# A change to a kernel

A Trainium2 kernel in raw Bass. Each change is traced through the code before it is run; then its result is given, and at the end why.

## The inputs

From the reference program:

~~~python
D_MODEL = 1024
BATCH = 1
SEQ = 1024
DEPTH = 1
CHUNK = 64
LEFT_CHUNKS = 8
BAND = LEFT_CHUNKS + 1
CONV_WIDTH = D_MODEL // 2
CONV_GROUP = 64
CONV_GROUPS = CONV_WIDTH // CONV_GROUP
CONV_K = 3
HEAD_DIM = 64
N_HEADS = (D_MODEL - CONV_WIDTH) // HEAD_DIM
ATTN_WIDTH = N_HEADS * HEAD_DIM
MIX_WIDTH = CONV_WIDTH + ATTN_WIDTH
IN_COLS = 3 * CONV_WIDTH + 3 * ATTN_WIDTH
REL_CLIP = 128
REL_TABLE = (CHUNK - 1) + REL_CLIP + 1
D_FF = 4 * D_MODEL
EPS = 1e-6
NEG_INF = -1e30
kernel_name = "hybrid_conv_chunkattn_block"
_drawn_inputs = setup_inputs
def setup_inputs(seed: int = 0) -> dict:
    key = jax.random.key(seed)
    ks = jax.random.split(key, 16)
    f32 = jnp.float32
    nrm = lambda k, shp, sc: jax.random.normal(k, shp, f32) * sc
    gain = lambda k, shp: 1.0 + 0.01 * jax.random.normal(k, shp, f32)
    return {
        "x": jax.random.normal(ks[0], (BATCH, SEQ, D_MODEL), f32),
        "norm_mix_g": gain(ks[1], (DEPTH, D_MODEL)),
        "w_in": nrm(ks[2], (DEPTH, D_MODEL, IN_COLS), D_MODEL ** -0.5),
        "conv_w": nrm(ks[3], (DEPTH, CONV_K, CONV_WIDTH), CONV_K ** -0.5),
        "conv_b": nrm(ks[4], (DEPTH, CONV_WIDTH), 0.01),
        "q_norm_g": gain(ks[5], (DEPTH, HEAD_DIM)),
        "k_norm_g": gain(ks[6], (DEPTH, HEAD_DIM)),
        "rel_bias": nrm(ks[7], (DEPTH, N_HEADS, REL_TABLE), 0.1),
        "conv_out_g": gain(ks[8], (DEPTH, CONV_WIDTH)),
        "attn_out_g": gain(ks[9], (DEPTH, ATTN_WIDTH)),
        "w_out": nrm(ks[10], (DEPTH, MIX_WIDTH, D_MODEL), MIX_WIDTH ** -0.5),
        "norm_mlp_g": gain(ks[11], (DEPTH, D_MODEL)),
        "w_mlp_in": nrm(ks[12], (DEPTH, D_MODEL, D_FF), D_MODEL ** -0.5),
        "w_mlp_out": nrm(ks[13], (DEPTH, D_FF, D_MODEL), D_FF ** -0.5),
    }
def setup_inputs(seed=0):
    import zlib
    import numpy as np
    out = dict(_drawn_inputs(seed))
    spreads = {}
    factors = {'norm_mix_g': 3.826,
     'conv_b': 64.0,
     'q_norm_g': 8.0,
     'k_norm_g': 8.0,
     'conv_out_g': 58.037,
     'attn_out_g': 56.689,
     'norm_mlp_g': 36.648,
     'rel_bias': 5.814}
    for name, (base, spread) in spreads.items():
        noise = np.random.default_rng([zlib.crc32(name.encode()), seed]).standard_normal(out[name].shape)
        drawn = base * np.exp(spread * noise) if base else spread * noise
        out[name] = __import__('jax').numpy.asarray(drawn.astype(out[name].dtype))
    for name, factor in factors.items():
        out[name] = (out[name] * factor).astype(out[name].dtype)
    return out
~~~

## The kernel

This version passes the check below. Parts that the changes do not touch are left out, as marked.

~~~python
import concourse.bass as bass
from concourse import mybir
from contextlib import ExitStack
F32 = mybir.dt.float32
F32R = mybir.dt.float32r
ALU = mybir.AluOpType
ACT = mybir.ActivationFunctionType
AX = mybir.AxisListType
P = 128
SEQ = 1024
DM = 1024
FF = 4 * DM
CHUNK = 64
LEFT = 8
CW = DM // 2
# ... lines 16 to 21 left out
NT = SEQ // P
KD = DM // P
HALF = 512
NH2 = SEQ // HALF
NPAIR = CW // P
PAIR = P // HD
MAXB = LEFT * CHUNK // P + 1
BANDW = MAXB * P
UNITS = NT * PAIR
# ... lines 31 to 35 left out
PASSES = ((0, 0), (0, 1), (1, 0))
HI, LO = 0, 1
CBASE = {"q": 3 * CW, "k": 4 * CW, "v": 5 * CW, "C": CW, "H": 2 * CW, "B": 0}
ORDER = ("q", "k", "v", "C", "H", "B")
NW = len(ORDER)
NSLOT = 3
def build(nc, x, norm_mix_g, w_in, conv_w, conv_b, q_norm_g, k_norm_g, rel_bias,
          conv_out_g, attn_out_g, w_out, norm_mlp_g, w_mlp_in, w_mlp_out, out):
    ctx = ExitStack()
    with ctx:
        BASE = 16512
        KB = 1024
        RA, RB, RC, RD, RE = (BASE + KB * o for o in (0, 64, 96, 128, 192))
        def plan(at):
            cur = [at]
# ... lines 51 to 58 left out
        actT = nc.alloc_sbuf_tensor_at("actT", [P, 2, KD, SEQ], F32R, offset=RA)
        xin = nc.alloc_sbuf_tensor_at("xin", [P, NT, DM], F32, offset=RB)
        ymix = nc.alloc_sbuf_tensor_at("ymix", [P, NT, KD, P], F32, offset=RB)
        put, top = plan(RB)
        w1 = put("w1", [P, 2, 2, KD, P], F32R)
# ... lines 64 to 78 left out
        wo = nc.alloc_sbuf_tensor_at("wo", [P, KD, 2, DM], F32R, offset=RD)
# ... lines 80 to 82 left out
        wsl = put("wsl", [P, NSLOT, 2, KD, P], F32R)
# ... lines 84 to 93 left out
        woraw = nc.alloc_sbuf_tensor_at("woraw", [P, 2 * KD, SEQ], F32, offset=RA)
# ... lines 95 to 98 left out
        raw = put("raw", [P, 2, KD * P], F32)
# ... lines 100 to 102 left out
        prm_all = put("prm_all", [P, 6, NPAIR], F32)
# ... lines 104 to 109 left out
        negm = put("negm", [P, UNITS], F32)
        esum = put("esum", [P, UNITS], F32)
# ... lines 112 to 116 left out
        def col(t):
            c = (t + NT // 2) % NT * P
            return slice(c, c + P)
        W0, W1_, W2_, CB, CG, AG = range(6)
        PJ = ctx.enter_context(nc.psum_tensor("PJ", [P, 2, HALF], F32))
        SC = ctx.enter_context(nc.psum_tensor("SC", [P, 2 * HALF], F32))
        PT = ctx.enter_context(nc.psum_tensor("PT", [P, 2 * HALF], F32))
        OB = ctx.enter_context(nc.psum_tensor("OB", [P, HALF], F32))
        SS = ctx.enter_context(nc.psum_tensor("SS", [P, HALF], F32))
        UP, UQ = OB[:, 0:2 * P].rearrange("p (b c) -> p b c", b=2), OB[:, 2 * P:4 * P]
        MM2BANK = [SC[:, 0:HALF], SC[:, HALF:2 * HALF], PT[:, 0:HALF], PT[:, HALF:2 * HALF], OB[:, :], SS[:, :]]
# ... lines 128 to 132 left out
        ssx_done sdx_done rsx_done xs_done tr_done xhi_done xlo_done junk_done
        whi_done w_ready proj_done ones_done vt_done sc_done pt_done pv_done us_done uq_done oq_done ot_done
# ... lines 135 to 137 left out
        wohi_done wo_ready ymhi_done ym_ready mix_done hadd_done
        mm1_done mm2_done relu_done hsq_done hhi_done hlo_done acc_done
        """.split()
        s = {n: ctx.enter_context(nc.semaphore(n)) for n in names}
        PRIMED = 3
# ... lines 143 to 147 left out
        wor_in = [ctx.enter_context(nc.semaphore(f"wor_in{i}")) for i in range(KD)]
# ... lines 149 to 154 left out
        N_B = NPAIR * NW
        RAW_B = N_B // 2
        G = 2 * NW
# ... lines 158 to 161 left out
        def _(sp):
            def load_in(it, w, more=0):
                cols = bass.ds(it * P + (CBASE[ORDER[w]] + more * P), P)
                sp.dma_start(raw_k[:, w % 2], w_in_t[:, :, cols]).then_inc(raw_in[w % 2], 16)
# ... lines 166 to 171 left out
            for i, g in enumerate((q_norm_g, k_norm_g)):
# ... lines 173 to 181 left out
            with sp.Fori(1, NPAIR) as nxt:
# ... lines 183 to 185 left out
            for w in range(2, NW):
                sp.wait_ge(s["w_ready"], (NPAIR - 1) * NW + w - 1)
                load_in(NPAIR - 1, w)
            sp.wait_ge(s["proj_done"], PRIMED + (NPAIR - 1) * G + 9)
            for k in range(KD):
# ... lines 191 to 218 left out
        def _(pool):
# ... lines 220 to 223 left out
            with pool.Fori(0, NPAIR) as it:
                for w in range(NW):
                    sl = w % NSLOT
                    pool.wait_ge(raw_in[w % 2], it * (NW // 2 * 16) + 16 * (w // 2 + 1))
                    wait_alone(pool, s["proj_done"], it * G + (PRIMED + (w + 1 if w >= NSLOT else w - 2)))
                    nc.gpsimd.tensor_copy(wsl[:, sl, HI], raw_k[:, w % 2]).then_inc(s["whi_done"], 1)
                    pool.wait_ge(s["whi_done"], it * NW + (w + 1))
                    nc.gpsimd.tensor_tensor(wsl[:, sl, LO], raw_k[:, w % 2], wsl[:, sl, HI].bitcast(F32),
                                            ALU.subtract).then_inc(s["w_ready"], 1)
            pool.wait_ge(s["tr_done"], NT + NT // 2)
            with pool.Fori(0, NFB) as b:
                for j, (kind, f) in enumerate(D_ORDER):
                    pool.wait_ge(raw_in[j % 2], b * (ND // 2 * 16) + 16 * (RAW_B + j // 2 + 1))
                    if kind == "w1":
                        wait_alone(pool, s["mm1_done"], b * (2 * FT) + (PRIMED + 2 * f - 2))
                        hi, lo, src = w1[:, f % 2, HI], w1[:, f % 2, LO], raw_k[:, j % 2]
                    else:
                        wait_alone(pool, s["mm2_done"], b * (2 * NT) + 1)
                        hi, lo, src = w2[:, HI, f], w2[:, LO, f], raw[:, j % 2, :]
                    nc.gpsimd.tensor_copy(hi, src).then_inc(s["whi_done"], 1)
                    pool.wait_ge(s["whi_done"], b * ND + (N_B + j + 1))
                    nc.gpsimd.tensor_tensor(lo, src, hi.bitcast(F32), ALU.subtract).then_inc(s["w_ready"], 1)
        GROUPS = (("q", 0), ("k", 0), ("v", 0), ("q", 1), ("k", 1), ("v", 1),
                  ("C", 0), ("H", 0), ("B", 0), ("C", 1), ("H", 1), ("B", 1))
        QKGROUP = (0, 1, 3, 4)
        TURN = (-1, 0, 2, 3, 4, 6)
        OTURN = (5, 9)
        LAST_OTURN = 7
# ... lines 252 to 258 stand in the diff
            return n % 2 if n < 4 else 2
        def keys(u):
            return min(u // 2 + 1, MAXB)
        def score_at(u):
            return P if keys(u) == MAXB else 0
        @block.scalar
        def _(act):
            act.sem_inc(s["ss_read"], 2)
            act.dma_start(rb[:, :], rel_bias[0]).then_inc(s["rel_in"], 16)
            act.wait_ge(s["masks_ok"], 3)
            act.activation(osd[:, 0:1], eps[:, 0:1], ACT.Sqrt).then_inc(s["act_warm"], 1)
            def x_stats(t):
                act.wait_ge(x_in[t], 16)
                if t:
                    act.wait_ge(s["ssx_done"], t)
                act.activation(junk[:, :], xin[:, t, :], ACT.Square, accum_out=ssx[:, t:t + 1]).then_inc(s["ssx_done"], 1)
# ... lines 275 to 277 left out
            def x_hi(t):
                act.wait_ge(s["tr_done"], t + 1)
                act.activation(actT[:, HI, :, t * P:(t + 1) * P],
                               (SC, PT)[t % 2][:, :].rearrange("p (k c) -> p k c", c=P), ACT.Copy).then_inc(s["xhi_done"], 1)
# ... lines 282 to 288 left out
            def take(it, n):
# ... lines 290 to 292 left out
                act.wait_ge(s["proj_done"], it * G + (PRIMED + g + 1))
                act.activation(zs[:, n % 2], PJ[:, g % 2], ACT.Copy).then_inc(s["zs_done"], 1)
                squares(it, n, PJ[:, g % 2])
            def deviation(it, n):
                act.wait_ge(s["ones_done"], it * 6 + (n + 1))
                act.activation(sq[:, zbuf(n)], SS[:, :], ACT.Sqrt, bias=eps[:, 0:1], scale=1.0 / HD).then_inc(s["ss_read"], 1)
            def qk_hi(it, n):
                act.wait_ge(s["zn_done"], it * 4 + (n + 1))
                act.activation((qT, kT)[n % 2][:, HI, half(n // 2)], zs[:, n % 2], ACT.Copy).then_inc(s["hi_done"], 1)
            def v_copy(it, n):
                g = 2 + 3 * n
                act.wait_ge(s["proj_done"], it * G + (PRIMED + g + 1))
                act.activation(vT[:, :], PJ[:, g % 2], ACT.Copy).then_inc(s["vcopy_done"], 1)
            def v_hi(it, n):
                act.wait_ge(s["vt_done"], it * 2 + (n + 1))
                act.activation(V[:, 4 * n:4 * n + 4, :, HI],
                               PT[:, HALF:SEQ].rearrange("p (t a d) -> p t a d", t=4, a=PAIR), ACT.Copy
                               ).then_inc(s["vhi_done"], 1)
            def c_copy(it, n):
                g = 6 + 3 * n
                act.wait_ge(s["proj_done"], it * G + (PRIMED + g + 1))
                if n:
                    act.wait_ge(s["u_done"], it * 2 + 1)
                act.activation(cs[:, :], PJ[:, g % 2], ACT.Copy).then_inc(s["cs_done"], 1)
            def exps(it, u):
                L = P * keys(u)
                act.wait_ge(s["sm_done"], it * UNITS + (u + 1))
                act.activation(prob[:, u % 2, 0:L], prob[:, u % 2, 0:L], ACT.Exp, bias=negm[:, u:u + 1], scale=-1.0,
                               accum_out=esum[:, u:u + 1]).then_inc(s["exp_done"], 1)
            def pt_hi(it, u):
                L = P * keys(u)
                act.wait_ge(s["pt_done"], it * UNITS + (u + 1))
                act.activation(pT[:, HI, 0:L], PT[:, 0:L], ACT.Copy).then_inc(s["pthi_done"], 1)
# ... lines 326 to 328 left out
            def o_store(it, g):
                act.wait_ge(s["ot_done"], it * 2 + (g + 1))
                act.activation(ymix[:, 4 * g:4 * g + 4, bass.ds(it + NPAIR, 1), :].rearrange("p t o c -> p t (o c)"),
                               SS[:, :].rearrange("p (t c) -> p t c", c=P), ACT.Copy,
# ... lines 333 to 343 left out
            def ym_hi(t):
                act.activation(actT[:, HI, :, col(t)], ymix[:, t], ACT.Copy).then_inc(s["ymhi_done"], 1)
            def wo_hi(k):
                act.wait_ge(wor_in[k], 16)
                act.activation(wo[:, k, HI, :].rearrange("p (a c) -> p a c", a=2), woraw[:, 2 * k:2 * k + 2, 0:HALF], ACT.Copy
                               ).then_inc(s["wohi_done"], 1)
            def iteration(it, last):
                exps(it, 0)
                for u in range(UNITS):
                    if u + 1 < UNITS:
# ... lines 354 to 357 left out
                    if u == 1:
                        deviation(it, 2)
# ... lines 360 to 362 left out
                        qk_hi(it, 2)
                        v_copy(it, 1)
                    if u == 4:
                        deviation(it, 3)
                        v_hi(it, 1)
                    if u == 5:
                        c_copy(it, 0)
                    if u == 6:
                        qk_hi(it, 3)
                    if u == 9:
                        act.wait_ge(s["y_done"], it * 2 + 1)
                        squares(it, 4, zs[:, 2])
                    if u == 10:
                        o_dev(it, 0)
                        c_copy(it, 1)
                    if u == 11:
# ... lines 379 to 391 stand in the diff
                    bias_load(it + 1)
                    qk_hi(it + 1, 0)
                    deviation(it + 1, 1)
                    o_dev(it, 1)
                    v_copy(it + 1, 0)
                    qk_hi(it + 1, 1)
# ... lines 398 to 409 stand in the diff
                    wo_hi(4)
                    o_store(it, 1)
                    act.wait_ge(s["znc_done"], 2 * NPAIR)
# ... lines 413 to 419 stand in the diff
            x_hi(NT - 2)
            x_hi(NT - 1)
            take(0, 1)
            deviation(0, 0)
            qk_hi(0, 0)
            deviation(0, 1)
            v_copy(0, 0)
            act.wait_ge(s["skew_out"], 16)
            bias_load(0)
            v_hi(0, 0)
            qk_hi(0, 1)
            with act.Fori(0, NPAIR - 1) as it:
                iteration(it, False)
            iteration(NPAIR - 1, True)
# ... lines 434 to 440 stand in the diff
                act.activation(ymix[:, t].rearrange("p k c -> p (k c)"), h[:, t, :], ACT.Square,
                               accum_out=ssx[:, t:t + 1]).then_inc(s["ssx_done"], 1)
                act.wait_ge(s["ssx_done"], NT + t + 1)
                act.activation(sdx[:, t:t + 1], ssx[:, t:t + 1], ACT.Sqrt, bias=eps[:, 0:1],
                               scale=1.0 / DM).then_inc(s["sdx_done"], 1)
                if t + 2 < NT:
                    ym_hi(t + 2)
                if t >= 1:
                    hn_hi(t - 1)
            hn_hi(NT - 1)
            with act.Fori(0, NFB) as b:
                def h_relu(g):
                    act.wait_ge(s["mm1_done"], b * (2 * FT) + (PRIMED + g + 1))
                    act.activation(relu[:, g % 2], PJ[:, g % 2], ACT.Relu).then_inc(s["relu_done"], 1)
                def h_hi(g):
                    act.wait_ge(s["hsq_done"], b * (2 * FT) + (g + 1))
                    act.activation(hid[:, HI, g // 2, half(1 - g % 2)], hsq[:, g % 2], ACT.Copy
# ... lines 458 to 462 left out
        def _(dve):
            vec = nc.vector
            vec.memset(eps[:, :], EPS).then_inc(s["masks_ok"], 1)
            vec.memset(bias[0:HD, :, BANDW - CHUNK:BANDW], NEG).then_inc(s["masks_ok"], 1)
            vec.memset(bias[HD:P, :, 0:CHUNK], NEG).then_inc(s["masks_ok"], 1)
            vec.memset(ones[:, :].bitcast(F32), 0.0).then_inc(s["mask_set"], 1)
            dve.wait_ge(s["mask_set"], 1)
            vec.memset(ones[0:HD, 0:HD].bitcast(F32), 1.0).then_inc(s["mask_set"], 1)
            vec.memset(ones[HD:P, HD:P].bitcast(F32), 1.0).then_inc(s["mask_set"], 1)
            flat = BANDW - CLIP
            dve.wait_ge(s["rel_in"], 16)
            vec.tensor_copy(rev[:, 0:flat], rb[:, NTAB - 1:NTAB].broadcast_to([NHEAD, flat])).then_inc(s["rev_built"], 1)
            vec.tensor_copy(rev[:, flat:flat + NTAB - 1], rb[:, NTAB - 2::-1]).then_inc(s["rev_built"], 1)
            vec.tensor_copy(rev[:, flat + NTAB - 1:REVW],
                            rb[:, 0:1].broadcast_to([NHEAD, REVW - flat - NTAB + 1])).then_inc(s["rev_built"], 1)
            def x_scale(t):
                dve.wait_ge(s["sdx_done"], t + 1)
                vec.reciprocal(rsx[:, t:t + 1], sdx[:, t:t + 1]).then_inc(s["rsx_done"], 1)
# ... lines 481 to 488 stand in the diff
                x_scale(t)
                if t >= 2:
                    dve.wait_ge(s["xhi_done"], t - 1)
                    lo_part(t - 2, slice((t - 2) * P, (t - 1) * P))
            def squares_lo(it, n):
                dve.wait_ge(s["sqh_done"], it * 6 + (n + 1))
                vec.tensor_tensor(sql[:, n % 2], sq[:, zbuf(n)], sqh[:, n % 2].bitcast(F32), ALU.subtract
                                  ).then_inc(s["sql_done"], 1)
            def inverse(it, n, part=None, extra=0):
                b = zbuf(n)
                c = slice(0, HALF) if part is None else slice(part * (HALF // 2), (part + 1) * (HALF // 2))
                if part != 1:
                    dve.wait_ge(s["ss_read"], it * 8 + (TURN[n] + 3 + extra))
                op = vec.reciprocal(sq[:, b, c], sq[:, b, c])
                if part != 0:
                    op.then_inc(s["rs_done" if n < 4 else "rsc_done"], 1)
# ... lines 505 to 508 left out
            def qk_lo(it, n):
                dst = (qT, kT)[n % 2]
                dve.wait_ge(s["hi_done"], it * 4 + (n + 1))
                vec.tensor_tensor(dst[:, LO, half(n // 2)], zs[:, n % 2], dst[:, HI, half(n // 2)].bitcast(F32),
                                  ALU.subtract).then_inc(s["qklo_done"], 1)
            def conv_gate(it, n):
                g = 7 + 3 * n
                dve.wait_ge(s["proj_done"], it * G + (PRIMED + g + 1))
                dve.wait_ge(s["cs_done"], it * 2 + (n + 1))
                dve.wait_ge(s["halo_done"], it * 2 + (n + 1))
                vec.tensor_tensor(ub[:, 2:HALF + 2], PJ[:, g % 2], cs[:, :], ALU.mult).then_inc(s["u_done"], 1)
            def conv_tap(it, n, i):
                z = zs[:, 2]
                if i == 0:
# ... lines 523 to 526 left out
                    vec.tensor_scalar(z, ub[:, 2:HALF + 2], prm[:, W2_:W2_ + 1], prm[:, CB:CB + 1], ALU.mult, ALU.add
                                      ).then_inc(s["t1_done"], 1)
                if i == 1:
                    dve.wait_ge(s["t1_done"], it * 2 + (n + 1))
                    vec.scalar_tensor_tensor(z, ub[:, 1:HALF + 1], prm[:, W1_:W1_ + 1], z, ALU.mult, ALU.add
                                             ).then_inc(s["t2_done"], 1)
                if i == 2:
                    dve.wait_ge(s["t2_done"], it * 2 + (n + 1))
                    vec.scalar_tensor_tensor(z, ub[:, 0:HALF], prm[:, W0:W0 + 1], z, ALU.mult, ALU.add
# ... lines 536 to 539 left out
            def conv_out(it, n):
                g = 8 + 3 * n
                dve.wait_ge(s["proj_done"], it * G + (PRIMED + g + 1))
                vec.tensor_tensor(zs[:, 2], PJ[:, g % 2], zs[:, 2], ALU.mult).then_inc(s["y_done"], 1)
            def conv_scale(it, n):
                dve.wait_ge(s["rsc_done"], it * 2 + (n + 1))
                vec.scalar_tensor_tensor(ymix[:, 4 * n:4 * n + 4, bass.ds(it, 1), :].rearrange("p t o c -> p t (o c)"),
                                         zs[:, 2].rearrange("p (t c) -> p t c", c=P), prm[:, CG:CG + 1],
                                         sq[:, 2].rearrange("p (t c) -> p t c", c=P), ALU.mult, ALU.mult
                                         ).then_inc(s["znc_done"], 1)
            def v_lo(it, n):
                dve.wait_ge(s["vhi_done"], it * 2 + (n + 1))
                t = slice(4 * n, 4 * n + 4)
                vec.tensor_tensor(V[:, t, :, LO], PT[:, HALF:SEQ].rearrange("p (t a d) -> p t a d", t=4, a=PAIR),
                                  V[:, t, :, HI].bitcast(F32), ALU.subtract).then_inc(s["vlo_done"], 1)
            def scores(it, u):
                L = P * keys(u)
                wait_alone(dve, s["sc_done"], it * UNITS + (u + 1))
                c0 = score_at(u)
                vec.tensor_tensor_reduce(out=prob[:, u % 2, 0:L], in0=SC[:, c0:c0 + L], in1=bias[:, u % 2, BANDW - L:BANDW],
                                         scale=-1.0, scalar=3.0e38, op0=ALU.add, op1=ALU.min,
                                         accum_out=negm[:, u:u + 1]).then_inc(s["sm_done"], 1)
            def pt_lo(it, u):
                L = P * keys(u)
                dve.wait_ge(s["pthi_done"], it * UNITS + (u + 1))
                vec.tensor_tensor(pT[:, LO, 0:L], PT[:, 0:L], pT[:, HI, 0:L].bitcast(F32), ALU.subtract
                                  ).then_inc(s["ptlo_done"], 1)
            def u_sum(it, u):
                dve.wait_ge(s["pv_done"], it * UNITS + (u + 1))
                if u >= 2:
                    dve.wait_ge(s["uq_done"], it * UNITS + (u - 1))
                vec.tensor_reduce(uT[:, u % 2], UP.rearrange("p b c -> p c b"), AX.X, ALU.add
                                  ).then_inc(s["us_done"], 1)
            og = on[:, :, :].rearrange("p g (u d) -> p g u d", d=HD)
            def o_sum(it, j):
                dve.wait_ge(s["uq_done"], it * UNITS + 2 * (j + 1))
                vec.tensor_reduce(og[:, j // 4, 2 * (j % 4):2 * (j % 4) + 2], UQ.rearrange("p (u a d) -> p u d a", u=2, a=2),
                                  AX.X, ALU.add).then_inc(s["oq_done"], 1)
            def per_unit(a):
                return a[:, :].rearrange("p (u o) -> p u o", o=1).broadcast_to([P, 8, HD])
            def o_scale(it, g):
                dve.wait_ge(s["exp_done"], it * UNITS + 8 * (g + 1))
                vec.reciprocal(orl[:, :], esum[:, 8 * g:8 * g + 8]).then_inc(s["rl_done"], 1)
                dve.wait_ge(s["rl_done"], it * 2 + (g + 1))
                dve.wait_ge(s["oq_done"], it * (UNITS // 2) + 4 * (g + 1))
                vec.tensor_tensor(og[:, g], og[:, g], per_unit(orl), ALU.mult).then_inc(s["osc_done"], 1)
                dve.wait_ge(s["osc_done"], it * 2 + (g + 1))
                vec.tensor_tensor(osq[:, :], on[:, g], on[:, g], ALU.mult).then_inc(s["osq_done"], 1)
                dve.wait_ge(s["osq_done"], it * 2 + (g + 1))
                vec.tensor_reduce(oss[:, :], osq[:, :].rearrange("p (u d) -> p u d", d=HD), AX.X, ALU.add
                                  ).then_inc(s["oss_done"], 1)
            def o_norm(it, g):
                dve.wait_ge(s["osd_done"], it * 2 + (g + 1))
                vec.reciprocal(ors[:, :], osd[:, :]).then_inc(s["ors_done"], 1)
                dve.wait_ge(s["ors_done"], it * 2 + (g + 1))
                vec.tensor_tensor(og[:, g], og[:, g], per_unit(ors), ALU.mult).then_inc(s["on_done"], 1)
            def ym_lo(t):
                dve.wait_ge(s["ymhi_done"], t + 1)
                vec.tensor_tensor(actT[:, LO, :, col(t)], ymix[:, t], actT[:, HI, :, col(t)].bitcast(F32), ALU.subtract
                                  ).then_inc(s["ym_ready"], 1)
            def wo_lo(k):
                dve.wait_ge(s["wohi_done"], k + 1)
                vec.tensor_tensor(wo[:, k, LO, :].rearrange("p (a c) -> p a c", a=2), woraw[:, 2 * k:2 * k + 2, 0:HALF],
# ... lines 603 to 609 stand in the diff
                    inverse(it, 2, 0)
                if at == "2a":
                    inverse(it, 2, 1)
                if at == "2b":
                    qk_scale(it, 2)
                    squares_lo(it, 3)
                if at == "3b":
                    qk_lo(it, 2)
                if at == "4b":
                    inverse(it, 3, 0)
                if at == "5a":
                    inverse(it, 3, 1)
                if at == "5b":
                    qk_scale(it, 3)
                    v_lo(it, 1)
                if at == "6b":
                    qk_lo(it, 3)
                if at == "7a":
                    conv_gate(it, 0)
                if at == "7b":
                    conv_tap(it, 0, 0)
                    conv_tap(it, 0, 1)
                if at == "8a":
                    conv_tap(it, 0, 2)
                if at == "9a":
                    conv_out(it, 0)
                if at == "9b":
                    o_scale(it, 0)
                if at == "10a":
                    squares_lo(it, 4)
                if at == "10b":
                    o_norm(it, 0)
                if at == "11b":
                    inverse(it, 4, 0)
                if at == "12a":
# ... lines 645 to 667 stand in the diff
                vec.memset(ub[:, 0:2], 0.0).then_inc(s["halo_done"], 1)
                dve.wait_ge(s["bias_in"], it * 64 + 64)
                scores(it, 0)
                for u in range(UNITS):
                    if u % 2 and u >= 3:
                        o_sum(it, (u - 3) // 2)
                    if u + 1 < UNITS:
                        scores(it, u + 1)
                    if u >= 1:
                        u_sum(it, u - 1)
                    extras(it, f"{u}a", last)
                    pt_lo(it, u)
                    extras(it, f"{u}b", last)
                if not last:
                    inverse(it + 1, 0, 0)
                    u_sum(it, UNITS - 1)
                    squares_lo(it + 1, 1)
                    inverse(it + 1, 0, 1)
                    qk_scale(it + 1, 0)
                    o_sum(it, UNITS // 2 - 1)
                    o_scale(it, 1)
                    inverse(it + 1, 1)
                    qk_scale(it + 1, 1)
                    qk_lo(it + 1, 0)
                    o_norm(it, 1)
                    qk_lo(it + 1, 1)
# ... lines 694 to 713 stand in the diff
                dve.wait_ge(s["xhi_done"], t + 1)
                lo_part(t, slice(t * P, (t + 1) * P))
# ... lines 716 to 723 stand in the diff
            qk_lo(0, 0)
            v_lo(0, 0)
            qk_lo(0, 1)
            with dve.Fori(0, NPAIR - 1) as it:
                iteration(it, False)
            iteration(NPAIR - 1, True)
            for t in range(NT):
                dve.wait_ge(xr_in[t], 16)
                for a in range(2):
                    if t == NT - 1 and a == 1:
# ... lines 734 to 740 stand in the diff
                    dve.wait_ge(s["g_again"], 16)
                dve.wait_ge(s["sdx_done"], NT + t + 1)
                vec.reciprocal(rsx[:, t:t + 1], sdx[:, t:t + 1]).then_inc(s["rsx_done"], 1)
                dve.wait_ge(s["rsx_done"], NT + t + 1)
                vec.scalar_tensor_tensor(ymix[:, t].rearrange("p k c -> p (k c)"), h[:, t, :], rsx[:, t:t + 1], gB[:, :],
# ... lines 746 to 754 stand in the diff
                    vec.scalar_tensor_tensor(hsq[:, g % 2], PJ[:, g % 2], 0.0, relu[:, g % 2], ALU.max, ALU.mult
                                             ).then_inc(s["hsq_done"], 1)
                def h_lo(g):
                    dve.wait_ge(s["hhi_done"], b * (2 * FT) + (g + 1))
                    c = half(1 - g % 2)
                    vec.tensor_tensor(hid[:, LO, g // 2, c], hsq[:, g % 2], hid[:, HI, g // 2, c].bitcast(F32),
                                      ALU.subtract).then_inc(s["hlo_done"], 1)
                for g in range(2 * FT):
                    h_square(g)
                    h_lo(g)
                for m in range(2 * NT):
                    t, a = m // 2, m % 2
                    dve.wait_ge(s["mm2_done"], b * (2 * NT) + (m + 2))
                    vec.tensor_tensor(h[:, t, half(a)], MM2BANK[2 * (t % 3) + a], h[:, t, half(a)], ALU.add
                                      ).then_inc(s["acc_done"], 1)
        @block.tensor
        def _(pe):
            mm = nc.tensor.matmul
            pe.sem_inc(s["proj_done"], PRIMED)
            pe.sem_inc(s["mm1_done"], PRIMED)
            pe.wait_ge(s["consts"], 2)
            def x_transpose(t):
# ... lines 777 to 779 left out
                bank = (SC, PT)[t % 2]
                for k in range(KD):
                    last = nc.tensor.transpose(bank[:, k * P:(k + 1) * P], xin[:, t, k * P:(k + 1) * P], ident[:, :])
                last.then_inc(s["tr_done"], 1)
            def group_product(it, g, r, first=False):
                kind, hf = GROUPS[g]
                w, k, (a, b) = ORDER.index(kind), r // 3, PASSES[r % 3]
                if r == 0:
                    if hf == 0:
# ... lines 789 to 798 left out
                last = mm(PJ[:, g % 2], wsl[:, w % NSLOT, a, k], actT[:, b, k, half(hf)],
                          start=(r == 0), stop=(r == 3 * KD - 1))
                if r == 3 * KD - 1:
                    last.then_inc(s["proj_done"], 1)
            def sum_squares(it, n, extra=0):
                pe.wait_ge(s["sql_done"], it * 6 + (n + 1))
                pe.wait_ge(s["ss_read"], it * 8 + (TURN[n] + 2 + extra))
                mm(SS[:, :], ones[:, :], sqh[:, n % 2], start=True, stop=False)
                mm(SS[:, :], ones[:, :], sql[:, n % 2], start=False, stop=True).then_inc(s["ones_done"], 1)
            def score(it, u):
# ... lines 809 to 813 left out
                if u:
                    pe.wait_ge(s["sm_done"], it * UNITS + u)
                at = score_at(u)
                k0 = (t - nb + 1) * P - at
                for c0, c1 in ((at, min(HALF, at + nb * P)), (HALF, at + nb * P)):
                    if c0 < c1:
                        for n, (a, b) in enumerate(PASSES):
                            last = mm(SC[:, c0:c1], qT[hp, a, t * P:(t + 1) * P], kT[hp, b, k0 + c0:k0 + c1],
                                      start=(n == 0), stop=(n == 2))
                last.then_inc(s["sc_done"], 1)
            def prob_transpose(it, u):
                pe.wait_ge(s["exp_done"], it * UNITS + (u + 1))
                if u == 8:
                    pe.wait_ge(s["vlo_done"], it * 2 + 2)
                if u:
                    pe.wait_ge(s["ptlo_done"], it * UNITS + u)
                for j in range(keys(u)):
                    last = nc.tensor.transpose(PT[:, j * P:(j + 1) * P], prob[:, u % 2, j * P:(j + 1) * P], ident[:, :])
                last.then_inc(s["pt_done"], 1)
            def prob_v(it, u):
                t, hh = u // 2, u % 2
                nb = keys(u)
                pe.wait_ge(s["ptlo_done"], it * UNITS + (u + 1))
                if u == 0:
                    pe.wait_ge(s["vlo_done"], it * 2 + 1)
                if u % 2 == 0 and u:
                    pe.wait_ge(s["oq_done"], it * (UNITS // 2) + u // 2)
                for j in range(nb):
                    last = mm(UP,
                              V[:, t - nb + 1 + j, hh].rearrange("p a d -> p (a d)"), pT[:, :, j * P:(j + 1) * P],
                              start=(j == 0), stop=(j == nb - 1))
                last.then_inc(s["pv_done"], 1)
            def u_transpose(it, u):
                pe.wait_ge(s["us_done"], it * UNITS + (u + 1))
                nc.tensor.transpose(UQ[:, u % 2 * P:(u % 2 + 1) * P], uT[:, u % 2], ident[:, :]).then_inc(s["uq_done"], 1)
            def o_transpose(it, g, turn):
                pe.wait_ge(s["on_done"], it * 2 + (g + 1))
                pe.wait_ge(s["ss_read"], it * 8 + (turn + 2))
# ... lines 852 to 857 stand in the diff
                    last = nc.tensor.transpose(PT[:, HALF + t * P:HALF + (t + 1) * P], vT[:, t * P:(t + 1) * P], ident[:, :])
                last.then_inc(s["vt_done"], 1)
            def iteration(it, last):
                n = 0
                def fill(count):
                    nonlocal n
                    for m in range(n, n + count):
                        g = NLEAD + m // (3 * KD)
                        group_product(it + g // G, g % G, m % (3 * KD))
                    n += count
                def extras(at):
                    if at == "1a":
                        sum_squares(it, 2)
                    if at == "4a":
                        sum_squares(it, 3)
                    if at == "4b":
                        v_transpose(it, 1)
                    if at == "10b":
# ... lines 876 to 885 stand in the diff
                    if u >= 2:
                        u_transpose(it, u - 2)
                    if u + 1 < UNITS:
                        score(it, u + 1)
                    fill(count // 2)
                    extras(f"{u}a")
                    if u >= 1:
                        prob_v(it, u - 1)
                    prob_transpose(it, u)
                    fill(count - count // 2)
                    extras(f"{u}b")
                if not last:
                    rest = REST + 4 * 3 * KD - n
                    fill(rest - 54)
                    u_transpose(it, UNITS - 2)
                    prob_v(it, UNITS - 1)
                    fill(6)
                    u_transpose(it, UNITS - 1)
                    fill(12)
                    sum_squares(it + 1, 1)
                    fill(18)
                    v_transpose(it + 1, 0)
                    fill(12)
                    o_transpose(it, 1, OTURN[1])
# ... lines 910 to 917 stand in the diff
            pe.wait_ge(s["xlo_done"], 4)
            for g in (0, 1):
                for r in range(3 * KD):
                    if r in (8, 16):
                        x_transpose(4 + 2 * g + r // 16)
                    group_product(0, g, r, first=True)
                if g:
                    sum_squares(0, 0, 1)
            for r in range(3 * KD):
                group_product(0, 2, r)
            sum_squares(0, 1, 1)
            pe.wait_ge(s["xlo_done"], NT)
            for r in range(3 * KD):
                group_product(0, 3, r)
                if r == 10:
                    v_transpose(0, 0)
# ... lines 934 to 968 stand in the diff
            with pe.Fori(0, NFB) as b:
                for g in range(2 * FT):
                    f = g // 2
                    if g % 2 == 0:
                        pe.wait_ge(s["w_ready"], b * ND + (N_B + D_ORDER.index(("w1", f)) + 1))
                    if g >= 2:
                        pe.wait_ge(s["hsq_done"], b * (2 * FT) + (g - 1))
                    for k in range(KD):
                        for n, (x0, x1) in enumerate(PASSES):
                            last = mm(PJ[:, g % 2], w1[:, f % 2, x0, k], actT[:, x1, k, half(1 - g % 2)],
                                      start=(k == 0 and n == 0), stop=(k == KD - 1 and n == 2))
                    last.then_inc(s["mm1_done"], 1)
                def mm2(t, a, f):
                    for n, (x0, x1) in enumerate(PASSES):
                        last = mm(MM2BANK[2 * (t % 3) + a], hid[:, x0, f, col(t)], w2[:, x1, f, half(a)],
                                  start=(f == 0 and n == 0), stop=(f == FT - 1 and n == 2))
                    if f == FT - 1:
                        last.then_inc(s["mm2_done"], 1)
# ... lines 987 to 1016 left out
~~~

## The check

Each version is built for the chip and then run in the instruction-level simulator with its race detector on. The run must end, and the outputs must be finite and agree with the reference within bounds. A version can fail by a data race, a semaphore race, a deadlock, NaN or inf, wrong values, a read of memory that it has not written, or a refusal by the build. The simulator fills memory that was never written with NaN and refuses most reads of bytes that still belong to an earlier tile. The race detector takes semaphore waits and drains, with what follows from them, as order. Queue order serves between TensorE's matmuls and transposes, except in the row-tile case below; on another engine it does not order a compute instruction's write after an earlier compute instruction's read, whatever the distance. It also counts as data races, when nothing orders them, two engines on one PSUM bank and 32-partition quadrant, reads included; two matmuls from different row tiles of one tiling mode into one bank and quadrant; and two Pool instructions in which different Q7 cores both read or both write the same 16 partitions, the cores being counted from each operand's start partition. A wait on an engine's compute instruction covers its earlier compute instructions. Most reads of SBUF or PSUM bytes last written under another tensor's name are refused, padding included.

## Change 1, to the kernel above

~~~diff
--- before.py
+++ after.py
@@ -252,7 +252,7 @@
         NLEAD = 4
         REST = (G - NLEAD) * 3 * KD
         FILL = (15,) * 12 + (12,) * 4
-        FILL_LAST = (13,) * 14 + (10, 0)
+        FILL_LAST = (14,) * 13 + (10, 0, 0)
         def half(n):
             return slice(n * HALF, (n + 1) * HALF)
         def zbuf(n):
@@ -379,13 +379,17 @@
                         deviation(it, 4)
                     if u == 12:
                         o_store(it, 0)
-                    if u == (14 if last else 13):
+                    if u == 13:
                         act.wait_ge(s["y_done"], it * 2 + 2)
                         squares(it, 5, zs[:, 2])
                     if u == 14 and not last:
                         take(it + 1, 0)
-                    if u == 15 and not last:
+                    if u == 15:
                         deviation(it, 5)
+                    if u == 14 and last:
+                        act.wait_ge(s["proj_done"], PRIMED + NPAIR * G)
+                        ym_hi(0)
+                        wo_hi(0)
                 if not last:
                     deviation(it + 1, 0)
                     take(it + 1, 1)
@@ -398,12 +402,9 @@
                     v_hi(it + 1, 0)
                     o_store(it, 1)
                 else:
-                    act.wait_ge(s["proj_done"], PRIMED + NPAIR * G)
-                    ym_hi(0)
-                    wo_hi(0)
+                    ym_hi(1)
                     wo_hi(1)
                     wo_hi(2)
-                    deviation(it, 5)
                     act.wait_ge(s["pv_done"], NPAIR * UNITS)
                     wo_hi(3)
                     o_dev(it, 1)
@@ -413,7 +414,6 @@
                     act.activation(osd[:, 0:1], eps[:, 0:1], ACT.Copy).then_inc(s["mix_done"], 1)
                     for k in range(5, KD):
                         wo_hi(k)
-                    ym_hi(1)
             act.wait_ge(s["rev_out"], 16)
             act.dma_start(skewd, bass.AP(revd.tensor, VARY, [[REVW, NHEAD], [0, P], [1, SKEW]])).then_inc(s["skew_out"], 16)
             take(0, 0)
@@ -434,7 +434,7 @@
             def hn_hi(t):
                 act.wait_ge(s["tr_done"], NT + t + 1)
                 act.activation(actT[:, HI, :, col(t)],
-                               (SC, PT)[t % 2][:, :].rearrange("p (k c) -> p k c", c=P), ACT.Copy).then_inc(s["xhi_done"], 1)
+                               (PT, SC)[t % 2][:, :].rearrange("p (k c) -> p k c", c=P), ACT.Copy).then_inc(s["xhi_done"], 1)
             for t in range(NT):
                 act.wait_ge(s["hadd_done"], 2 * t + 2)
                 act.wait_ge(s["ym_ready"], t + 1)
@@ -481,8 +481,8 @@
                 dve.wait_ge(s["rsx_done"], t + 1)
                 vec.scalar_tensor_tensor(xin[:, t, :], xin[:, t, :], rsx[:, t:t + 1], gB[:, :],
                                          ALU.mult, ALU.mult).then_inc(s["xs_done"], 1)
-            def lo_part(t, cols):
-                vec.tensor_tensor(actT[:, LO, :, cols], (SC, PT)[t % 2][:, :].rearrange("p (k c) -> p k c", c=P),
+            def lo_part(t, cols, banks=(SC, PT)):
+                vec.tensor_tensor(actT[:, LO, :, cols], banks[t % 2][:, :].rearrange("p (k c) -> p k c", c=P),
                                   actT[:, HI, :, cols].bitcast(F32), ALU.subtract).then_inc(s["xlo_done"], 1)
             dve.wait_ge(s["g_in"], 16)
             for t in range(NT):
@@ -603,7 +603,6 @@
                                   wo[:, k, HI, :].rearrange("p (a c) -> p a c", a=2).bitcast(F32), ALU.subtract
                                   ).then_inc(s["wo_ready"], 1)
             def extras(it, at, last):
-                gate1, tap1, tap23, out1, lo5 = ("12b", "13a", "13b", "14b", "15a") if last else ("11b", "12b", "13a", "13b", "14a")
                 if at == "0b":
                     squares_lo(it, 2)
                 if at == "1b":
@@ -645,23 +644,27 @@
                     inverse(it, 4, 1)
                 if at == "12b":
                     conv_scale(it, 0)
-                if at == gate1:
+                if at == "11b":
                     conv_gate(it, 1)
-                if at == tap1:
+                if at == "12b":
                     conv_tap(it, 1, 0)
-                if at == tap23:
+                if at == "13a":
                     conv_tap(it, 1, 1)
                     conv_tap(it, 1, 2)
-                if at == out1:
+                if at == "13b":
                     conv_out(it, 1)
-                if at == lo5:
+                if at == "14a":
                     squares_lo(it, 5)
-                if not last:
-                    if at == "15a":
+                if at == "14b" and last:
+                    ym_lo(0)
+                if at == "15a":
+                    if last:
+                        wo_lo(0)
+                    else:
                         squares_lo(it + 1, 0)
-                    if at == "15b":
-                        inverse(it, 5)
-                        conv_scale(it, 1)
+                if at == "15b":
+                    inverse(it, 5)
+                    conv_scale(it, 1)
             def iteration(it, last):
                 dve.wait_ge(s["ss_read"], it * 8 + 4)
                 vec.tensor_copy(prm[:, :], prm_all[:, :, bass.ds(it, 1)].rearrange("p a o -> p (a o)")).then_inc(s["prm_ready"], 1)
@@ -694,20 +697,15 @@
                     v_lo(it + 1, 0)
                 else:
                     u_sum(it, UNITS - 1)
-                    ym_lo(0)
-                    wo_lo(0)
+                    ym_lo(1)
                     wo_lo(1)
                     wo_lo(2)
                     o_sum(it, UNITS // 2 - 1)
                     o_scale(it, 1)
                     wo_lo(3)
                     o_norm(it, 1)
-                    wo_lo(4)
-                    inverse(it, 5)
-                    conv_scale(it, 1)
-                    for k in range(5, KD):
+                    for k in range(4, KD):
                         wo_lo(k)
-                    ym_lo(1)
             dve.wait_ge(s["masks_ok"], 3)
             squares_lo(0, 0)
             for t in (NT - 2, NT - 1):
@@ -716,8 +714,8 @@
             dve.wait_ge(s["prm_in"], 16 * 10)
             vec.tensor_scalar(gqk[:, 0:1], gqk[:, 0:1], HD ** -0.5, None, ALU.mult).then_inc(s["prm_g"], 1)
             dve.wait_ge(s["prm_g"], 1)
+            squares_lo(0, 1)
             inverse(0, 0, extra=1)
-            squares_lo(0, 1)
             qk_scale(0, 0)
             inverse(0, 1, extra=1)
             qk_scale(0, 1)
@@ -734,7 +732,7 @@
                         dve.wait_ge(s["mm2_done"], 1)
                     else:
                         dve.wait_ge(s["proj_done"], PRIMED + G * NPAIR + 2 * t + a + 1)
-                    vec.tensor_tensor(h[:, t, half(a)], PJ[:, a], h[:, t, half(a)], ALU.add).then_inc(s["hadd_done"], 1)
+                    vec.tensor_tensor(h[:, t, half(a)], SC[:, half(a)] if t == 1 else PJ[:, a], h[:, t, half(a)], ALU.add).then_inc(s["hadd_done"], 1)
                 if t + 2 < NT:
                     ym_lo(t + 2)
                 if t == 0:
@@ -746,9 +744,9 @@
                                          ALU.mult, ALU.mult).then_inc(s["xs_done"], 1)
                 if t >= 1:
                     dve.wait_ge(s["xhi_done"], NT + t)
-                    lo_part(t - 1, col(t - 1))
+                    lo_part(t - 1, col(t - 1), (PT, SC))
             dve.wait_ge(s["xhi_done"], 2 * NT)
-            lo_part(NT - 1, col(NT - 1))
+            lo_part(NT - 1, col(NT - 1), (PT, SC))
             with dve.Fori(0, NFB) as b:
                 def h_square(g):
                     dve.wait_ge(s["relu_done"], b * (2 * FT) + (g + 1))
@@ -852,6 +850,20 @@
                 for t in range(4):
                     last = nc.tensor.transpose(SS[:, t * P:(t + 1) * P], on[:, g, t * P:(t + 1) * P], ident[:, :])
                 last.then_inc(s["ot_done"], 1)
+            def w_out_products(t, hf, k):
+                for n, (a, b) in enumerate(PASSES):
+                    last = mm(SC[:, half(hf)] if t == 1 else PJ[:, hf], actT[:, a, k, col(t)], wo[:, k, b, half(hf)],
+                              start=(k == 0 and n == 0), stop=(k == KD - 1 and n == 2))
+                if k == KD - 1:
+                    last.then_inc(s["mm2_done" if t == NT - 1 and hf else "proj_done"], 1)
+            def w_out_both(k, tiles=(0, 1)):
+                for t in tiles:
+                    if k == 0:
+                        pe.wait_ge(s["ym_ready"], t + 1)
+                    if t == 0:
+                        pe.wait_ge(s["wo_ready"], k + 1)
+                    for hf in range(2):
+                        w_out_products(t, hf, k)
             def v_transpose(it, n):
                 pe.wait_ge(s["vcopy_done"], it * 2 + (n + 1))
                 for t in range(4):
@@ -876,10 +888,10 @@
                         sum_squares(it, 4)
                     if at == "11b":
                         o_transpose(it, 0, OTURN[0])
-                    if at == "14b" and not last:
+                    if at == "14b":
                         sum_squares(it, 5)
-                    if at == "15b":
-                        sum_squares(*((it, 5) if last else (it + 1, 0)))
+                    if at == "15b" and not last:
+                        sum_squares(it + 1, 0)
                 score(it, 0)
                 for u in range(UNITS):
                     count = (FILL_LAST if last else FILL)[u]
@@ -910,8 +922,16 @@
                     fill(6)
                 else:
                     assert n == REST
+                    w_out_both(0, (0,))
                     u_transpose(it, UNITS - 2)
                     prob_v(it, UNITS - 1)
+                    w_out_both(0, (1,))
+                    w_out_both(1)
+                    u_transpose(it, UNITS - 1)
+                    for k in range(2, KD):
+                        w_out_both(k)
+                        if k == 5:
+                            o_transpose(it, 1, LAST_OTURN)
             for t in range(4):
                 x_transpose(t)
             pe.wait_ge(s["mask_set"], 3)
@@ -934,35 +954,22 @@
             with pe.Fori(0, NPAIR - 1) as it:
                 iteration(it, False)
             iteration(NPAIR - 1, True)
-            def w_out_products(t, hf, k):
-                for n, (a, b) in enumerate(PASSES):
-                    last = mm(PJ[:, hf], actT[:, a, k, col(t)], wo[:, k, b, half(hf)],
-                              start=(k == 0 and n == 0), stop=(k == KD - 1 and n == 2))
-                if k == KD - 1:
-                    last.then_inc(s["mm2_done" if t == NT - 1 and hf else "proj_done"], 1)
             def h_transpose(t):
                 pe.wait_ge(s["xs_done"], NT + t + 1)
                 if t >= 2:
                     pe.wait_ge(s["xlo_done"], NT + t - 1)
-                bank = (SC, PT)[t % 2]
+                bank = (PT, SC)[t % 2]
                 for k in range(KD):
                     last = nc.tensor.transpose(bank[:, k * P:(k + 1) * P], ymix[:, t, k, :], ident[:, :])
                 last.then_inc(s["tr_done"], 1)
-            pe.wait_ge(s["ym_ready"], 1)
-            for k in range(KD):
-                pe.wait_ge(s["wo_ready"], k + 1)
-                for hf in range(2):
-                    w_out_products(0, hf, k)
-                if k == 0:
-                    u_transpose(NPAIR - 1, UNITS - 1)
-                if k == 3:
-                    o_transpose(NPAIR - 1, 1, LAST_OTURN)
-            for t in range(1, NT):
+            for t in range(2, NT):
                 pe.wait_ge(s["ym_ready"], t + 1)
                 for hf in range(2):
-                    pe.wait_ge(s["hadd_done"], 2 * t - 1 + hf)
+                    pe.wait_ge(s["hadd_done"], 2 * t - 1 + hf if t > 2 else 1 + hf)
                     for k in range(KD):
                         w_out_products(t, hf, k)
+                if t == 2:
+                    h_transpose(0)
                 h_transpose(t - 1)
             h_transpose(NT - 1)
             pe.wait_ge(s["xlo_done"], 2 * NT)
~~~

### Trace

1. Hunks in order.
- FILL_LAST: the last iteration's projections on PE, 14 each for units 0..12, then 10, 0, 0.
- ACT unit extras: squares 5 at u=13, deviation 5 at u=15, and at u=14 of the last iteration `ym_hi(0)`, `wo_hi(0)` behind proj_done.
- ACT tail: `ym_hi(1)` moves to the front, deviation 5 leaves.
- hn_hi and lo_part: banks (PT, SC) for the MLP transposes.
- DVE extras: the last iteration takes the common slots; `ym_lo(0)` at 14b, `wo_lo(0)` at 15a, inverse and conv_scale 5 at 15b.
- DVE tail: `ym_lo(1)` goes early, then wo_lo 4..7 after o_norm.
- DVE prologue: squares_lo(0,1) before inverse(0,0).
- DVE residual: tile 1 is read from SC.
- PE: w_out_products moves up, w_out_both is new, sum_squares 5 goes to 14b, the last iteration's tail interleaves tiles 0 and 1, and the later loop starts at t=2 with h_transpose(0) inside it.

2. Fill count. 14*13 + 10 = 192, and REST = (12-4)*24 = 192, so `assert n == REST` holds. Group 10 is m=144..167 and completes at the end of unit 11; group 11 is m=168..191 and completes in the second half of unit 13 (5 + 5). Does `conv_gate(it,1)` at 11b hang? Its group completes after prob_transpose(11), and nothing in that half fill needs 11b. `conv_out` at 13b needs group 11, issued on PE after prob_transpose(13), which needs only exps(13). No cycle there.

3. ACT u=13 waits `y_done >= 2*it+2`, from DVE 13b after pt_lo(13). DVE needs pt_hi(13) first. The exact place of pt_hi inside the loop is left out; the non-last iteration already uses u=13 with 13b. At u=14, `proj_done >= PRIMED + NPAIR*G` is met by PE in unit 13, before PE needs anything of unit 14.

4. `ym_hi(0)` reads ymix[:,0]. Are its writers ordered? conv_scale(it,0) runs on DVE at 12b, before scores(14) and scores(15), whose sm_done the exps wait for. o_store(it,0) is on ACT at u=12. After it come exps(14), whose exp_done prob_transpose(14) awaits, and pt_hi(14), which awaits pt_done. If exps and pt_hi stand in the left-out lines as the counts suggest, ordering follows. The target actT columns for t=0 are 512..639, released by proj_done. woraw lies in columns 0..511 of the same bytes, so ym tiles 0 and 1 do not touch it.

5. wo_hi(0) writes wo[:,0]. The tail already placed wo_hi 0..2 behind the same proj_done wait, and the new place keeps that wait. Address plans are left out, so the aliasing itself is not settled further.

6. SS turns. sum_squares(5) waits for ss_read 8*it+8, issued at 14b after squares_lo 5 at DVE 14a. deviation(5) at ACT u=15 raises ss_read to 8*it+9, which `inverse` at 15b (TURN 6 + 3) and o_transpose (LAST_OTURN 7 + 2) ask for. The counts agree.

7. PJ and SC at the tail. w_out_both(0,(0,)) waits ym_ready 1, from ym_lo(0) at 14b, behind conv_gate(1) and conv_out(1), the last readers of PJ. Tile 1 writes SC after prob_v(15), which waits ptlo_done 16; scores(15), the last SC reader, precedes that on DVE. Both bank uses are ordered.

8. Now the tail by hand, with it = NPAIR-1 = 3, starting with PE.
- w_out_both(0,(0,)): ym_ready 1, wo_ready 1, both from units 14 and 15.
- u_transpose(14), prob_v(15).
- w_out_both(0,(1,)): ym_ready 2. DVE runs u_sum(15) (pv_done available), then ym_lo(1), after ACT's ym_hi(1). Met.
- w_out_both(1): wo_ready 2, from wo_hi(1)/wo_lo(1). Met.
- u_transpose(15): us_done 16, met.
- k=2: wo_ready 3, met by wo_lo(2).
- k=3: wo_ready 4. DVE needs o_sum(7) (uq_done 16, met), o_scale(1), then wo_lo(3); ACT's wo_hi(3) needs pv_done, met.
- k=4: wo_ready 5. o_norm(1) needs o_dev(it,1), which follows oss; wo_hi(4) comes right after o_dev on ACT. Met.
- k=5: wo_ready 6, the question.

9. Where does the sixth wo_ready come from? `wo_lo(k)` alone increments it in printed lines; wo_lo(5) waits `s["wohi_done"], k + 1` = 6. The sixth wohi_done is `wo_hi(5)`, in `for k in range(5, KD): wo_hi(k)`. On the in-order ACT stream that loop stands after `wo_hi(4)`, `o_store(it, 1)`, the znc_done wait and the mix_done activation. o_store(3,1) begins with `act.wait_ge(s["ot_done"], it * 2 + (g + 1))` = 8.

10. Who makes ot_done 8? Each o_transpose gives one: three earlier iterations give 6, o_transpose(3,0) at 11b gives 7, and the eighth is `o_transpose(it, 1, LAST_OTURN)`. In the new PE code it comes under `if k == 5`, after the call `w_out_both(k)` of that same trip. That call, at t == 0, executes `pe.wait_ge(s["wo_ready"], k + 1)` = 6 first. So PE at k=5 waits for wo_lo(5), which waits for wo_hi(5), behind o_store on ACT, which waits for the transpose behind PE's wait. The cycle is closed. The removed block had the transpose at `if k == 3`, after a wait of only wo_ready 4.

11. Could anything break it? wo_ready has no printed priming, and Pool increments w_ready, another name. ACT cannot skip o_store. DVE reaches only wo_lo(4), giving 5. The cycle does not depend on timing.

12. Remaining places. proj_done order at k=7 would be t0 hf0, t0 hf1, t1 hf0, t1 hf1, matching `2 * t + a + 1`. For t=2, hadd_done 1 + hf frees PJ of tile 0. h_transpose(0) goes to PT and h_transpose(1) to SC; xs_done for tile 1 follows the DVE add that reads SC. In the prologue, squares_lo(0,1) needs sqh from ACT's squares of take(0,1), issued before deviation(0,0), so it does not stall. All of these come after or apart from the stall.

13. Weighing: the data order of the earlier moves is closed by printed waits, apart from left-out lines. The cycle PE k=5, DVE wo_lo(5), ACT o_store, PE o_transpose is certain on every schedule. The forecast is that the run stops in the last iteration's tail with PE, ACT and DVE all waiting.

Verdict before the run: it deadlocks (chance of passing: 3 in 100).

### Result

The version deadlocked.

~~~text
DeadlockException: Deadlock detected!
simulate(): machine quiescent with 37 timeline(s) still parked — deadlock:
  core 0 I-1828: parked on SemWait { wait: SyncWait { sync_type: semaphore, id: 170, ant_name: Some("wohi_done"), wait_mode: sem_ge_imm, wait_value: Some(6), wait_reg: None }, receive_overhead_ns: 7 }
  core 0 I-202: parked on SemWait { wait: SyncWait { sync_type: semaphore, id: 174, ant_name: Some("mix_done"), wait_mode: sem_ge_imm, wait_value: Some(1), wait_reg: None }, receive_overhead_ns: 0 }
  core 0 I-3604: parked on SemWait { wait: SyncWait { sync_type: semaphore, id: 171, ant_name: Some("wo_ready"), wait_mode: sem_ge_imm, wait_value: Some(6), wait_reg: None }, receive_overhead_ns: 29 }
[cut]
~~~

## Trying a fix

Steps 9 and 10 found it: `wohi_done` 6 is `wo_lo(5)`'s wait and `wo_ready` 6 is PE's at k=5. `mix_done` 1 waits behind `o_store`; the `ot_done` wait is not in the part shown before the cut. The repair must issue `o_transpose` before PE's sixth wait.

~~~diff
--- before.py
+++ after.py
@@ -931,5 +931,5 @@
                     for k in range(2, KD):
                         w_out_both(k)
-                        if k == 5:
+                        if k == 4:
                             o_transpose(it, 1, LAST_OTURN)
             for t in range(4):
~~~

After k=4 PE has waited only for `wo_ready` 5. That count comes from `wo_lo(4)`, behind `o_norm`, and from `wo_hi(4)`, ahead of `o_store`; so `on_done` 8 is met and `ot_done` 8 can follow. `ss_read` 33 comes from `deviation(it, 5)`. The tile order and accumulation groups stay. The remaining risk is a race that the stall hid, in the moved `wo_hi(0)`, whose aliases are partly left out, or in the tail's swapped banks. Chance of passing: 86 in 100.

The patched version passed the check.

The run confirms that the transpose after k = 4 ends the stall, and it shows no second fault; the patched version was not run on a chip. The patch cures the fault and adds no wait. The words "must issue" above are too strict: issuing `wo_hi(5)` ahead of `o_store(it, 1)` on ACT would also open this cycle (not run). It gives up only the transpose's place after the k = 5 products. The printed lines show another place, `if k == 3`. The other hunks passed together, and no run tested one of them alone.

## Why change 1 failed

The rule is from the code: each engine issues its stream in order, so an operation must not stand behind a wait whose increment needs that operation. Before the change the transpose ran after the k = 3 products, behind `wo_ready` 4, whose producers do not need it.

A chip would hang too (not run): the waits are ordinary semaphore waits, and the Trainium skill's page on debugging hangs lists unsatisfiable waits as a cause.

The trace in hindsight. The forecast was right; steps 9 and 10 decided it. Steps 7 and 8 give unit waits without the iteration offset: "waits ptlo_done 16", "us_done 16, met" and "uq_done 16, met" should each be 3*16 + 16 = 64 at it = 3, and this leaves the argument unchanged. Step 2 says that `prob_transpose(13)` needs only `exps(13)`, but it also waits for `ptlo_done`, that is for `pt_lo(12)`; this stands before 13b on DVE, so no cycle follows. Step 4 rested on the left-out placing of `exps` and `pt_hi`, and step 5 left the address aliasing open. The waits at 6 support step 8 up to k = 4, and the patched version shows that the other moves, taken together, pass the simulator.

To carry over. When an operation is moved later on its engine, in a loop or not, check for every wait that it now stands behind whether that wait's increment depends, directly or through the in-order streams of other engines, on the moved operation.
